# A change to a kernel

A Trainium2 kernel in raw Bass. Each change is traced through the code before it is run; then its result is given, and at the end why.

## The inputs

From the reference program:

~~~python
D_MODEL = 1024
BATCH = 1
SEQ = 256
DEPTH = 2
GRID_W = 64
CTX_LEN = 256
HEAD_DIM = 64
D_CONV = 512
CONV_K = 31
NA_HEADS = 8
NA_MAX_ROWS = 8
NA_COLS = 16
WA_HEADS = 8
WA_KV_HEADS = 2
WA_WINDOW = 128
WA_BLOCK = 128
ROPE_BASE = 10000.0
EPS = 1e-6
D_NA = NA_HEADS * HEAD_DIM
D_WA = WA_HEADS * HEAD_DIM
D_WA_KV = WA_KV_HEADS * HEAD_DIM
SPLIT_SIZES = (2 * D_CONV, D_CONV, D_NA, D_NA, D_NA, D_NA, D_WA, D_WA_KV, D_WA_KV, D_WA, 3 * D_MODEL)
D_IN = sum(SPLIT_SIZES)
SPLIT_POINTS = tuple(int(v) for v in np.cumsum(SPLIT_SIZES)[:-1])
SPLIT_STARTS = (0,) + SPLIT_POINTS
NSA_HEADS = 8
NSA_GROUPS = 2
CMP_BLOCK = 32
CMP_STRIDE = 16
CMP_HIDDEN = 256
SEL_BLOCK = 64
SEL_TOPK = 8
NSA_WINDOW = 512
SWA_HEADS = 8
SWA_GROUPS = 2
SWA_WINDOW = 128
FOX_HEADS = 8
FOX_GATE_BIAS = 3.0
Q_BLOCK = 128
REL_BUCKETS = 32
REL_MAX_DIST = 128
D_FF = 2816
N_BRANCH = 3
LN_EPS = 1e-5
DN_ALPHA = (2 * DEPTH) ** 0.25
DN_BETA = (8 * DEPTH) ** -0.25
W_A = NSA_HEADS * HEAD_DIM
def setup_inputs(seed=0):
    out = dict(first_inputs(seed))
    for name, value in second_inputs(seed + 1).items():
        if name != "x":
            out[name + "_2"] = value
    return out
def setup_inputs(seed=0):
    import zlib
    import numpy as np
    out = dict(_drawn_inputs(seed))
    spreads = {}
    factors = {'ctx': 3.548,
     'norm_g': 8.0,
     'b_ada': 5.718,
     'conv_b': 8.0,
     'cln_g': 8.0,
     'cln_b': 8.0,
     'na_q_norm': 8.0,
     'na_k_norm': 8.0,
     'na_rpb': 8.0,
     'wa_q_norm': 8.0,
     'wa_k_norm': 8.0,
     'wa_sink': 8.0,
     'cmp_pe_k_2': 8.0,
     'cmp_pe_v_2': 7.578,
     'cmp_k_w1_2': 3.358,
     'cmp_k_w2_2': 3.446,
     'swa_sinks_2': 8.0,
     'fox_b_f_2': 64.0,
     'b_gate_2': 64.0}
    for name, (base, spread) in spreads.items():
        noise = np.random.default_rng([zlib.crc32(name.encode()), seed]).standard_normal(out[name].shape)
        drawn = base * np.exp(spread * noise) if base else spread * noise
        out[name] = jnp.asarray(drawn.astype(out[name].dtype))
    for name, factor in factors.items():
        out[name] = (out[name] * factor).astype(out[name].dtype)
    return out
~~~

## The kernel

This version passes the check below. Parts that the changes do not touch are left out, as marked.

~~~python
from contextlib import ExitStack
import numpy as np
import concourse.bass as bass
from concourse import mybir
F32 = mybir.dt.float32
F32R = mybir.dt.float32r
ALU = mybir.AluOpType
ACT = mybir.ActivationFunctionType
AX = mybir.AxisListType
P = 128
D = 1024
KT = D // P
S = 256
DEPTH = 2
DH = 64
HEADS = 8
# ... lines 17 to 25 left out
NC_CMP = 15
CMP_T = 32
# ... lines 28 to 54 left out
    at, out = 0, {}
# ... lines 56 to 77 left out
        self.sem, self.n = sem, 0
def build(nc, wstream, xT, ctxT, cT, consts, vecs, rpb, rel, out):
    ctx = ExitStack()
    with ctx:
        names = {}
        def sb(name, shape, dt=F32, stack=ctx, side="left"):
# ... lines 84 to 86 left out
            return stack.enter_context(nc.sbuf_tensor(name, shape, dt, side=side))
        def count(name):
            return Count(ctx.enter_context(nc.semaphore(name)))
# ... lines 90 to 101 left out
        def const(name, rows=P):
            a, b = CONSTS[name]
            return cst[0:rows, a:b]
        def par(layer, name):
            a, b = VECS[name]
            return vec[:, layer, a:b]
# ... lines 108 to 113 left out
        step = count("step")
        read = count("read")
        mixed = count("mixed")
        gpart = count("gpart")
        hpart = count("hpart")
        lpart = count("lpart")
# ... lines 120 to 137 left out
        stored = count("stored")
        copied = count("copied")
        doubled = count("doubled")
# ... lines 141 to 146 left out
        values_taken = count("values_taken")
        values_turned = count("values_turned")
# ... lines 149 to 154 stand in the diff
        def load_ahead(sp, n):
            each_chunk(sp, min(n, CHUNKS + 1 - RING - g0[0]), lambda i, s: load_one(sp, i, s))
# ... lines 157 to 168 left out
        def round_half(act, c, i, half):
# ... lines 170 to 172 left out
            act.activation(w_hi[:, c % 2, h], ring[:, (c + 2 * i) % RING, h], ACT.Copy).then_inc(hi_done.sem, 1)
# ... lines 174 to 177 left out
        def rest_half(dve, c, i, half):
# ... lines 179 to 182 left out
            dve.tensor_tensor(w_lo[:, c % 2, h], ring[:, (c + 2 * i) % RING, h],
                              w_hi[:, c % 2, h].bitcast(F32), ALU.subtract).then_inc(split_done.sem, 1)
# ... lines 185 to 202 left out
        def acc(s, n, at=0):
# ... lines 204 to 232 left out
        def pe_side_by_side(pe, hi, lo, before, tok=S):
# ... lines 234 to 285 left out
                def _(sp):
                    for c in range(RING):
                        if c >= 2:
                            sp.wait_ge(landed[c % 2].sem, 16 * (c // 2))
                        sp.dma_start(ring[:, c, :], wstream[c]).then_inc(landed[c % 2].sem, 16)
                @block.scalar
                def _(act):
                    act.dma_start(c_in[:], cT).then_inc(loaded.sem, 16)
                    act.wait_ge(landed[0].sem, 16)
                    for half in range(2):
                        h = slice(half * HALF, (half + 1) * HALF)
                        act.activation(w_hi[:, 0, h], ring[:, 0, h], ACT.Copy).then_inc(hi_done.sem, 1)
                    act.wait_ge(loaded.sem, 16)
                    act.activation(c_in[:], c_in[:], ACT.Silu).then_inc(step.sem, 1)
                @block.vector
                def _(dve):
                    for half in range(2):
                        h = slice(half * HALF, (half + 1) * HALF)
                        dve.wait_ge(hi_done.sem, 1 + half)
                        dve.tensor_tensor(w_lo[:, 0, h], ring[:, 0, h], w_hi[:, 0, h].bitcast(F32),
                                          ALU.subtract).then_inc(split_done.sem, 1)
            step.n, loaded.n = 1, 16
        def condition(dve, c_both):
            c0 = conditioned.n
# ... lines 310 to 330 left out
        def mod_stage(mod, rows, tables):
            r0, lb, t0, m0 = rooted.n, loaded.n, rows_turned.n, modulated.n
            with nc.Block() as block:
                @block.sync
                def _(sp):
                    sp.wait_ge(read.sem, read.n + 2)
                    sp.dma_start(table, tables[2][:]).then_inc(loaded.sem, 16)
                    sp.wait_ge(loaded.sem, lb + 16)
                @block.tensor
                def _(pe):
                    turn_rows(pe, rows, 2 * KT, 0)
                    pe.matmul(psum[0:2 * HEADS, 2048:2048 + 511], tables[0][:], tables[1][:], start=True, stop=True
                              ).then_inc(read.sem, 1)
                @block.scalar
                def _(act):
                    inverse_root(act, psum[:, 1024:1024 + 2 * S], rs[:], eps_col, r0)
                    act.wait_ge(read.sem, read.n + 1)
                    act.activation(tables[2][:], psum[0:2 * HEADS, 2048:2048 + 511], ACT.Copy).then_inc(read.sem, 1)
                @block.vector
                def _(dve):
                    modulation(dve, mod[:, 0:2 * KT, :], par(0, "b_ada")[:, 0:2 * KT], 0, t0 + 1, m0)
                    for source, by, o in (("wa_sink", -1.0, "wa_minus_sink"), ("sinks", -1.0, "minus_sinks"),
                                          ("b_gate", 0.5, "half_b_gate")):
                        dve.tensor_scalar(vec[:, :, slice(*VECS[o])], vec[:, :, slice(*VECS[source])], by,
                                          None, ALU.mult)
                    scales_of(dve, 0, mod, m0 + 2)
# ... lines 357 to 361 left out
        def ada_stage(rows, scratch, tables):
            n = ADA_FIRST
            c0, q0, x_loaded = conditioned.n, squared.n, stored.n + 32
            squares = {5: range(2), 6: range(2, 5), 7: range(5, 8)}
            early = CONSTS["ones_conv"][0]
            with nc.Block() as block:
                @block.sync
                def _(sp):
                    for j in range(n):
                        load_one(sp, j // 2, j % 2)
                        if j == 0:
                            sp.dma_start(x[:, :, 0:S], xT).then_inc(stored.sem, 16)
                        if j == 1:
                            sp.dma_start(x[:, :, S:2 * S], ctxT).then_inc(stored.sem, 16)
                        if j == 2:
                            rel_sb, bucket, _tab = tables
                            sp.dma_start(cst[:, 0:early], consts[:, 0:early]).then_inc(loaded.sem, 16)
                            sp.dma_start(vec[:], vecs).then_inc(loaded.sem, 16)
                            sp.dma_start(rel_sb[:], rel).then_inc(loaded.sem, 16)
                            sp.dma_start(bucket[:], consts[0:32, N_RESIDENT:N_CONST]).then_inc(loaded.sem, 16)
                        if j == 4:
                            sp.dma_start(cst[:, early:], consts[:, early:N_RESIDENT]).then_inc(late_consts.sem, 16)
                @block.tensor
                def _(pe):
                    def sum_squares(k):
                        if k == 0:
                            pe.wait_ge(loaded.sem, loaded.n + 64)
                        pe.wait_ge(squared.sem, q0 + k + 1)
                        pe.matmul(psum[:, 1024:1024 + 2 * S], const("ones_model"), scratch(k), start=k == 0,
                                  stop=k == KT - 1)
                    pe.wait_ge(conditioned.sem, c0 + 2)
                    for j in range(n):
                        pe_acc(pe, j // 2, j % 2)
                        pe_stacked(pe, j // 2, j % 2, acc(j % 2, 256)[0:4], lambda k: c_both[:, k, :], True, True)
                        for k in squares.get(j - 1, ()):
                            sum_squares(k)
                    for k in squares[n - 1]:
                        sum_squares(k)
                @block.scalar
                def _(act):
                    act.preload_act_table_set(LN_AND_EXP)
                    for j in range(n):
                        i, s = j // 2, j % 2
                        round_next(act, i, s)
                        act.wait_ge(chunk_done.sem, g0[0] + s + 1 + 2 * i)
                        act.activation(columns(rows, 2 * i + s, 256), acc(s, 256)[0:4, :], ACT.Copy
                                       ).then_inc(acc_free.sem, 1)
                        if j == 5:
                            act.wait_ge(stored.sem, x_loaded)
                        for k in squares.get(j, ()):
                            act.activation(scratch(k), x[:, k, :], ACT.Square).then_inc(squared.sem, 1)
                @block.vector
                def _(dve):
                    condition(dve, c_both[:])
                    for j in range(n):
                        rest_next(dve, j // 2, j % 2)
# ... lines 418 to 423 left out
        def inverse_root(act, mean_square, rs, eps, done):
            act.activation(rs, mean_square, ACT.Ln, bias=eps).then_inc(rooted.sem, 1)
            act.wait_ge(rooted.sem, done + 1)
# ... lines 427 to 430 left out
        def model_norm(mod, scales, scratch):
            m0, u0, l0, s0 = mixed.n, upper.n, lower.n, scaled_x.n
            def act_steps(act):
                for k in range(KT):
                    act.wait_ge(scaled_x.sem, s0 + k + 1)
# ... lines 436 to 438 left out
                    o.then_inc(mixed.sem, 1)
                round_next(act, 0, 0)
            def pool_steps(pool):
                for k in range(KT):
                    pool.wait_ge(mixed.sem, m0 + k + 1)
# ... lines 444 to 459 left out
        class Moments:
            def __init__(self, order, mean_at, more=True):
# ... lines 462 to 464 left out
                self.total = x[:, KT - 1, S:]
                self.b, self.c0, self.q0, self.r0, self.p0 = step.n, centred.n, squared.n, rooted.n, partial.n
# ... lines 467 to 471 left out
            def add(self, dve, n):
                so_far = x[:, self.order[0], 0:S]
                if n > 1:
                    so_far = self.total
                    dve.wait_ge(partial.sem, self.p0 + n - 1)
                dve.tensor_tensor(self.total, so_far, x[:, self.order[n], 0:S], ALU.add).then_inc(partial.sem, 1)
# ... lines 478 to 487 stand in the diff
                    mm = pe.matmul(self.square, ones, x[:, k, S:], start=k == 0, stop=k == KT - 1)
                mm.then_inc(step.sem, 1)
                if self.more:
                    keep_awake(pe, 3, self.mean_at)
            def act(self, act, c):
# ... lines 493 to 498 left out
                for k in range(KT):
                    act.wait_ge(centred.sem, self.c0 + k + 1)
# ... lines 501 to 503 left out
            def dve(self, dve, c):
                dve.wait_ge(step.sem, self.b + 1)
                for k in range(KT):
                    dve.tensor_tensor(x[:, k, 0:S], x[:, k, 0:S], self.mean, ALU.subtract).then_inc(centred.sem, 1)
# ... lines 508 to 510 left out
        def layer_norm(layer, which):
            gains, biases = par(layer, f"ln{which}_g"), par(layer, f"ln{which}_b")
            r0, s0, u0, l0 = rooted.n, scaled_x.n, upper.n, lower.n
            c = g0[0] + 1
            def src(k):
                return x[:, k, 0:S]
            def act_steps(act):
                for k in range(KT):
                    act.wait_ge(scaled_x.sem, s0 + k + 1)
                    act.activation(x_hi[:, k, 0:S], src(k), ACT.Identity, bias=biases[:, k:k + 1]
                                   ).then_inc(upper.sem, 1)
                for k in range(KT):
                    act.wait_ge(lower.sem, l0 + k + 1)
                    act.activation(src(k), src(k), ACT.Identity, bias=biases[:, k:k + 1]).then_inc(affine.sem, 1)
# ... lines 525 to 739 left out
        def merge_stage(layer, branches, taps_left, y, sg, prod, op_hi, op_lo, tok, take_out, halves):
# ... lines 741 to 762 left out
            h0, t0, o0, ts0 = half_read.n, rows_turned.n, modulated.n, total_squares.n
# ... lines 764 to 784 left out
            b0, c0, q0, r0, s0, f0 = step.n, centred.n, squared.n, rooted.n, scaled_x.n, affine.n
# ... lines 786 to 816 left out
            with nc.Block() as block:
                @block.sync
                def _(sp):
                    if not later:
                        load_ahead(sp, n)
                        return
                    for j in range(n):
                        load_one(sp, j // 2, j % 2)
                        if j == own[first + ADA_LATER + 2]:
                            sp.wait_ge(modulated.sem, o0 + 4)
                            sp.dma_start(x[:, :, 0:S], xT).then_inc(stored.sem, 16)
                            sp.dma_start(x[:, :, S:2 * S], ctxT).then_inc(stored.sem, 16)
                @block.tensor
                def _(pe):
# ... lines 831 to 836 left out
                    for j, (kind, b, i) in enumerate(seq):
# ... lines 838 to 877 left out
                        if later and k in turns:
                            chunks, which = turns[k]
# ... lines 880 to 962 left out
                def _(dve):
# ... lines 964 to 968 left out
                    for j, (kind, b, i) in enumerate(seq):
# ... lines 970 to 975 left out
                        if later and k - 1 in turns:
                            chunks, which = turns[k - 1]
# ... lines 978 to 1077 left out
            def _(dve):
                dve.memset(eps_col, EPS)
                dve.memset(ln_eps_col, LN_EPS)
# ... lines 1081 to 1142 left out
        def glu_stage(layer, pads, glu_gate, tok, norm, na_bias):
            sets = tok // S
            n = GLU_CHUNKS
            lb, f0, p0 = loaded.n, parted.n, hpart.n
# ... lines 1147 to 1150 left out
                def _(sp):
                    if layer == 0:
                        sp.wait_ge(scaled_x.sem, scaled_x.n)
                    for a in range(2):
                        off = (layer * HEADS * 15 + 5 - a) * 31 + 15 - (GRID_W - 1)
                        sp.dma_start(na_bias[a * GRID_W:(a + 1) * GRID_W, raw:].rearrange("p (h r) -> p h r", h=HEADS),
                                     bass.AP(rpb.tensor, off, [[1, GRID_W], [15 * 31, HEADS], [1, RUN]])
                                     ).then_inc(loaded.sem, 16)
                    load_ahead(sp, n)
# ... lines 1160 to 1200 left out
                def _(pool):
                    norm.pool(pool)
                    for pad in pads:
                        pool.memset(pad[:, :, 0:PAD], 0.0)
                        pool.memset(pad[:, :, PAD + S:], 0.0)
# ... lines 1206 to 1237 left out
        class Conv:
# ... lines 1239 to 1247 left out
            def taps(self, dve, first, end):
                sets = self.tok // S
                for c in range(first, end):
                    ct, k = self.order[c]
                    src = self.pads[ct][:, 0:sets, k:k + S]
# ... lines 1253 to 1261 left out
        def qkv_stage(layer, tok, conv, nq, nk, nv, wq, wk, wv, tmp, st):
# ... lines 1263 to 1280 left out
            b, r0, w0, n0, t0, s0, f0, c0, d0 = (c.n for c in (
# ... lines 1282 to 1290 left out
                def _(sp):
                    for j in range(n):
                        load_one(sp, j // 2, j % 2)
                        if j == 6:
                            sp.wait_ge(finished.sem, c0 + 1)
                            for g, once in enumerate((slice(0, DH), slice(DH, P))):
                                for both in (slice(0, DH), slice(DH, P)):
                                    sp.dma_start(wk[both, g, :], wk_once[once, 0, :]).then_inc(doubled.sem, 16)
                    sp.wait_ge(doubled.sem, b0 + 64)
# ... lines 1300 to 1462 left out
                    def _(pe):
                        for t in range(a.length):
                            a.pe(pe, t)
                    @block.vector
                    def _(dve):
                        cuts = [conv.here + (conv.late - conv.here) * t // a.U for t in range(a.U + 1)]
                        for t in range(a.length):
                            a.dve(dve, t)
                            if t < a.U:
                                conv.taps(dve, cuts[t], cuts[t + 1])
                    @block.scalar
                    def _(act):
                        for t in range(a.length):
                            a.act_turned(act, t)
                            a.act_exp(act, t)
        for layer in range(DEPTH):
# ... lines 1479 to 1517 left out
        def ffn_stage(layer, norm, more=True, bias=None):
# ... lines 1519 to 1521 left out
            order = [(m + (5 if (g0[0] + up - 1) % 2 else 1)) % KT for m in range(KT)]
            moments = Moments(order, 512 * order[0] + S, more)
            d0, v0 = tile_done.n, updated.n
            r0, h0, l0, x0 = read.n, upper.n, lower.n, affine.n
            with ExitStack() as st:
# ... lines 1527 to 1541 left out
                with nc.Block() as block:
                    @block.sync
                    def _(sp):
                        if bias:
                            bias.sync(sp)
                        each_chunk(sp, min(up + down, CHUNKS - RING - g0[0]), lambda i, s: load_one(sp, i, s))
                    @block.tensor
                    def _(pe):
# ... lines 1550 to 1558 left out
                        def last_chunk(i, s):
# ... lines 1560 to 1562 left out
                            for m in order:
# ... lines 1564 to 1568 left out
                                mm.then_inc((chunk_done if m == order[-1] else tile_done).sem, 1)
# ... lines 1570 to 1594 left out
                    def _(act):
                        if norm:
                            norm.act(act)
                        def chunk(i, s):
# ... lines 1599 to 1602 left out
                            act.activation(gate[:, s, :], acc(s, S), ACT.Silu).then_inc(read.sem, 1)
# ... lines 1604 to 1611 left out
                    def _(dve):
                        if norm:
                            norm.dve(dve)
                        def chunk(i, s):
                            if not (norm and first(i, s)):
                                rest_next(dve, i, s)
                            dve.wait_ge(read.sem, r0 + s + 1 + 2 * i)
# ... lines 1619 to 1628 left out
                        for n, m in enumerate(order):
                            if n < KT - 1:
                                dve.wait_ge(tile_done.sem, d0 + n + 1)
                            else:
                                dve.wait_ge(chunk_done.sem, g0[0] + up + down)
                            o = dve.scalar_tensor_tensor(out=x[:, m, 0:S], in0=x[:, m, 0:S], scalar=DN_ALPHA,
                                                         in1=psum[:, 512 * m:512 * m + S], op0=ALU.mult, op1=ALU.add)
                            if n < KT - 1:
# ... lines 1637 to 1643 stand in the diff
                            rest_half(dve, g0[0] + up + down, 0, 0)
                        moments.dve(dve, g0[0] + up + down + 1)
                    @block.gpsimd
                    def _(pool):
                        def chunk(i, s):
                            j = 2 * i + s
                            pool.wait_ge(acc_free.sem, g0[0] + s + 1 + 2 * i)
                            pool.tensor_copy(h_hi[:, j, :], hid[:, s, :]).then_inc(upper.sem, 1)
                            pool.wait_ge(upper.sem, h0 + s + 1 + 2 * i)
                            pool.tensor_tensor(h_lo[:, j, :], hid[:, s, :], h_hi[:, j, :].bitcast(F32),
                                               ALU.subtract).then_inc(lower.sem, 1)
                        pairs_of(pool, chunk)
            read.n += up
# ... lines 1657 to 1661 left out
        def mix_stage(layer):
            with ExitStack() as st:
                kv_cmp, prod = x[:, 0:4, S:], x[:, 0:4, S:]
# ... lines 1665 to 1673 left out
                with ExitStack() as st2:
# ... lines 1675 to 1686 left out
                    fox_bias = [sb("fox_bias", [P, HEADS, P * (qt + 1)], stack=st, side="right") for qt in range(2)]
                    forget = Forget(layer, v_b, fox_bias, st)
# ... lines 1689 to 1704 left out
        def woven(steps, halves, extra=()):
            out, done = [], 0
# ... lines 1707 to 1713 left out
        def pe_half_columns(pe, j, half, hi, lo, kt, place, middle, before=None):
# ... lines 1715 to 1789 left out
        def attend_and_project(a, forget, plan):
            n = len(plan)
            u0, c0, d0 = upper.n, copied.n, doubled.n
# ... lines 1793 to 1799 left out
            with nc.Block() as block:
                @block.sync
                def _(sp):
                    for j in range(n):
                        load_one(sp, j // 2, j % 2)
                        if j == KEYS + 2:
                            forget.sync(sp)
                        if j == KEYS + 2:
                            sp.wait_ge(upper.sem, u0 + halves.index(KEYS) + 1)
                            sp.wait_ge(copied.sem, c0 + 2)
                            sp.wait_ge(acc_free.sem, g0[0] + KEYS + 1)
                            for part in plan[KEYS][1]:
                                t = part.bitcast(F32)
                                sp.dma_start(t[high, 0, :], t[low, 0, :]).then_inc(doubled.sem, 16)
                                sp.dma_start(t[low, 1, :], t[high, 1, :]).then_inc(doubled.sem, 16)
                    sp.wait_ge(doubled.sem, d0 + 64)
# ... lines 1816 to 1833 left out
                def _(act):
                    def take(j):
# ... lines 1836 to 1838 left out
                        if kind == "r":
                            act.activation(o, result(j)[:, :, 0:o.shape[2]], ACT.Copy).then_inc(acc_free.sem, 1)
                        elif kind == "kd":
                            for g, (r, done) in enumerate(((low, copied), (high, upper))):
                                act.activation(o[0][r, g, :], acc(j, S)[r], ACT.Copy).then_inc(done.sem, 1)
                        else:
                            act.activation(o[0], result(j), ACT.Copy, scale=scale).then_inc(upper.sem, 1)
                    def half_chunk(j, half):
                        if j and half == 0:
                            take(j - 1)
                        round_ahead(act, j, half)
# ... lines 1850 to 1855 stand in the diff
                        kind, o, scale = plan[j]
                        if kind == "kk":
                            dve.wait_ge(upper.sem, u0 + halves.index(j) + 1)
                            dve.scalar_tensor_tensor(out=o[1], in0=result(j), scalar=scale, in1=o[0].bitcast(F32),
                                                     op0=ALU.mult, op1=ALU.subtract).then_inc(acc_free.sem, 1)
                        elif kind == "kd":
                            dve.wait_ge(upper.sem, u0 + halves.index(j) + 1)
                            dve.wait_ge(copied.sem, c0 + 1)
                            for g, (r, done) in enumerate(((low, copied), (high, acc_free))):
                                dve.tensor_tensor(o[1][r, g, :], acc(j, S)[r], o[0][r, g, :].bitcast(F32),
                                                  ALU.subtract).then_inc(done.sem, 1)
# ... lines 1867 to 1881 left out
        def attend_and_merge(a, branches, y, sg, prod, bias, moments):
# ... lines 1883 to 1898 left out
            with nc.Block() as block:
                @block.sync
                def _(sp):
                    load_ahead(sp, n)
# ... lines 1903 to 1969 left out
                def _(dve):
# ... lines 1971 to 1975 left out
                    def take(j):
                        kind, b, i = seq[j]
                        if kind == "out":
                            xs = x[:, 2 * i:2 * i + 2, 0:S]
                            dve.wait_ge(chunk_done.sem, g0[0] + j + 1)
                            dve.scalar_tensor_tensor(out=xs, in0=xs, scalar=DN_ALPHA,
                                                     in1=acc(j, 2048 if i == 0 else 2 * S).rearrange(
                                                         "p (m t) -> p m t", m=2)[:, :, 0:S],
                                                     op0=ALU.mult, op1=ALU.add).then_inc(acc_free.sem, 1)
# ... lines 1985 to 1995 left out
                    def take_product(j, pieces):
# ... lines 1997 to 2011 left out
                        for piece in pieces if b else ():
# ... lines 2013 to 2018 left out
                            dve.tensor_tensor(dest, dest, prod[:, m, :], ALU.add).then_inc(added.sem, 1)
# ... lines 2020 to 2032 left out
                    for m in range(2):
                        xs = x[:, KT - 2 + m, 0:S]
                        dve.wait_ge(*((tile_done.sem, tile_done.n + 1), (chunk_done.sem, g0[0] + n))[m])
                        dve.scalar_tensor_tensor(out=xs, in0=xs, scalar=DN_ALPHA, in1=acc(n - 1, S, 512 * m),
                                                 op0=ALU.mult, op1=ALU.add).then_inc((updated, acc_free)[m].sem, 1)
# ... lines 2038 to 2050 left out
        def project_and_compress(layer, plan, norm, kkc, vc, v_b, gates, st):
            flat = sb("flat", [P, 4, CMP_T // 2, NC_CMP], stack=st)
            sb("half_line", [P, HALF_LINE], stack=st)
            both = sb("both", [P, 2, CMP_T // 2, P], F32R, stack=st)
            rows = sb("rows", [DH, 2, 256], stack=st)
            hidden = sb("hidden", [P, 4, 2 * NC_CMP], stack=st)
            W = 2 * NC_CMP
            VALUES, HIDDEN, KEYS = 2560, 3072, 3584
            n, m = len(plan) - 1, CMP_CHUNKS
            last = n + m
# ... lines 2061 to 2073 stand in the diff
                    def double(t, done):
                        sp.dma_start(t[high, 0:4:2], t[low, 0:4:2]).then_inc(done.sem, 16)
                        sp.dma_start(t[low, 1:4:2], t[high, 1:4:2]).then_inc(done.sem, 16)
                    for j in range(n + m + 1):
                        load_one(sp, j // 2, j % 2)
                        if j == 1:
                            sp.wait_ge(copied.sem, c0 + 1)
                            sp.wait_ge(acc_free.sem, g0[0] + 1)
                            double(kv_cmp, doubled)
                        if j == 3:
                            sp.wait_ge(upper.sem, u0 + 1)
                            sp.wait_ge(copied.sem, c0 + 3)
                            sp.wait_ge(acc_free.sem, g0[0] + 2)
                            for part in kk_sw:
                                double(part.bitcast(F32), stored)
                    sp.wait_ge(stored.sem, s0 + 64)
# ... lines 2090 to 2095 stand in the diff
                        pe.wait_ge(acc_free.sem, g0[0] + n + m)
                        for w in range(2):
                            for t in range(2):
                                at = HIDDEN + (2 * w + t) * W
                                mm = pe.matmul(psum[:, at:at + W], rows[:, w, t * P:t * P + P], const("fold", DH),
                                               start=True, stop=True)
                        mm.then_inc(step.sem, 1)
                    def second_layer():
                        pe.wait_ge(step.sem, b + 2)
                        for t in range(2):
                            mm = pe.matmul(psum[:, KEYS:KEYS + W], par(layer, "k_w2")[:, t * P:t * P + P],
                                           hidden[:, t, :], start=t == 0, stop=t == 1)
                        for g in range(2):
                            for t in range(2):
                                mm = pe.matmul(psum[0:NC_CMP, VALUES + g * DH:VALUES + (g + 1) * DH],
                                               hidden[:, 2 + t, g * NC_CMP:(g + 1) * NC_CMP],
                                               par(layer, "v_w2")[:, t * DH:t * DH + DH], start=t == 0, stop=t == 1)
                        mm.then_inc(step.sem, 1)
                    keep_awake(pe, 6, 1536)
                    for j, (kind, o, _) in enumerate(plan[:n]):
                        if kind == "r":
                            pe_rows(pe, j // 2, j % 2, S, 256)
                        elif j == 0:
# ... lines 2119 to 2127 stand in the diff
                    c = (g0[0] + last) % 2
                    for t in range(S // P):
# ... lines 2130 to 2140 left out
                            pe.matmul(o, lo, w_hi[:, c, w], start=False, stop=False)
                            mm = pe.matmul(o, hi, w_lo[:, c, w], start=False, stop=k == KT - 1)
# ... lines 2143 to 2161 stand in the diff
                        if kind == "r":
                            act.activation(o, a[:, :, 0:o.shape[2]], ACT.Copy).then_inc(acc_free.sem, 1)
                        elif kind == "st":
                            stack_upper(act, o, a, scale).then_inc(upper.sem, 1)
                        else:
                            t = o if kind == "kv" else o[0]
                            act.activation(t[low, 0:4:2], a[low], ACT.Copy).then_inc(copied.sem, 1)
                            act.activation(t[high, 1:4:2], a[high], ACT.Copy
# ... lines 2170 to 2188 left out
                    act.activation(kkc[0][:, :, 0:NC_CMP], psum[:, KEYS:KEYS + W].rearrange("p (g c) -> p g c", g=2),
                                   ACT.Copy).then_inc(step.sem, 1)
                    act.wait_ge(chunk_done.sem, g0[0] + last + 1)
                    act.activation(plan[n][1], acc(last % 2, 512).rearrange("p (m t) -> p m t", m=2), ACT.Copy
# ... lines 2193 to 2227 stand in the diff
                            if plan[j][0] == "st":
                                stack_lower(dve, o, result(j), scale).then_inc(acc_free.sem, 1)
                            else:
                                dve.wait_ge(copied.sem, c0 + 2)
                                for r, which, done in ((low, slice(0, 4, 2), copied), (high, slice(1, 4, 2), acc_free)):
# ... lines 2233 to 2239 stand in the diff
                    dve.tensor_copy(vc[:], psum[0:NC_CMP, VALUES:VALUES + 2 * DH].rearrange("p (g d) -> p g d", g=2)
                                    ).then_inc(step.sem, 1)
            upper.n += len(halves)
            copied.n += 3
# ... lines 2244 to 2250 stand in the diff
            used(n + m + 1)
        class Forget:
# ... lines 2253 to 2255 left out
            def after(part):
                return 2 * part + 1 if part < Forget.FIRST_HEAD else 13 + part
            def __init__(self, layer, v_b, fox_bias, st):
                self.layer, self.v_b, self.fox_bias = layer, v_b, fox_bias
                self.z = sb("z", [P, 2, 3 * 8], stack=st, side="right")
                self.lf = sb("lf", [P, 2, 2 * 8], stack=st, side="right")
# ... lines 2262 to 2269 stand in the diff
            def sync(self, sp):
                sp.wait_ge(step.sem, self.b + 10)
                sp.dma_start(c_table, self.c_rows).then_inc(rows_stored.sem, 16)
                sp.wait_ge(rows_stored.sem, self.w0 + 16)
                for qt in range(2):
                    nk = P * (qt + 1)
                    sp.dma_start(self.fox_bias[qt][:], bass.AP(c_table.tensor, 0, [[0, P], [S, HEADS], [1, nk]])
                                 ).then_inc(rows_spread.sem, 16)
            def dve(self, dve, part):
                b, z, lf = self.b, self.z, self.lf
                zz, neg, ab = z[:, :, 0:8], z[:, :, 8:16], z[:, :, 16:24]
                if part == 0:
                    dve.tensor_tensor(zz, self.v_b[:, :, 152:160], par(self.layer, "b_f").unsqueeze(1).to_broadcast(
                        [P, 2, 8]), ALU.add).then_inc(step.sem, 1)
# ... lines 2284 to 2286 left out
                    dve.scalar_tensor_tensor(out=ab, in0=neg, scalar=2.0, in1=zz, op0=ALU.mult, op1=ALU.subtract
                                             ).then_inc(step.sem, 1)
                if part == 2:
                    dve.wait_ge(step.sem, b + 5)
                    dve.tensor_tensor(lf[:, :, 0:8], neg, ab, ALU.subtract).then_inc(step.sem, 1)
                    dve.tensor_tensor(lf[:, :, 8:16], ab, neg, ALU.subtract).then_inc(step.sem, 1)
                if part == 4:
                    dve.wait_ge(step.sem, b + 8)
                    dve.tensor_copy(self.c_col[:], psum[:, self.SUMS:self.SUMS + 16].rearrange(
                        "p (t h) -> p t h", t=2)).then_inc(step.sem, 1)
                    dve.tensor_copy(self.c_rows, psum[0:HEADS, self.ROWS:self.ROWS + S]).then_inc(step.sem, 1)
                if part == self.FIRST_HEAD:
                    dve.wait_ge(step.sem, b + 9)
# ... lines 2300 to 2310 stand in the diff
                    act.wait_ge(step.sem, self.b + 3)
                    act.activation(ab, ab, ACT.Exp).then_inc(step.sem, 1)
                    act.wait_ge(step.sem, self.b + 4)
                    act.activation(ab, ab, ACT.Ln, bias=1.0).then_inc(step.sem, 1)
            def pe(self, pe, part):
                upto = const("upto")
                if part == 3:
                    pe.wait_ge(step.sem, self.b + 7)
                    at = self.SUMS
                    for qt in range(2):
                        for t in range(qt + 1):
                            mm = pe.matmul(psum[:, at + 8 * qt:at + 8 * qt + 8],
# ... lines 2323 to 2371 left out
        for layer in range(DEPTH):
# ... lines 2373 to 2378 left out
            def _(dve):
                dve.wait_ge(rooted.sem, rooted.n)
                for k in range(KT):
                    dve.scalar_tensor_tensor(out=x[:, k, 0:S], in0=x[:, k, 0:S], scalar=gains[:, k:k + 1],
                                             in1=rs[:, 0:S], op0=ALU.mult, op1=ALU.mult).then_inc(scaled_x.sem, 1)
            @block.scalar
            def _(act):
                for k in range(KT):
                    act.wait_ge(scaled_x.sem, scaled_x.n + k + 1)
                    act.activation(x[:, k, 0:S], x[:, k, 0:S], ACT.Identity, bias=biases[:, k:k + 1]
                                   ).then_inc(affine.sem, 1)
            @block.sync
            def _(sp):
                for k in range(KT):
                    sp.wait_ge(affine.sem, affine.n + k + 1)
                    sp.dma_start(out[:, k, :], x[:, k, 0:S]).then_inc(stored.sem, 16)
                sp.wait_ge(stored.sem, stored.n + 16 * KT)
# ... lines 2396 to 2434 left out
        at, main = n, 0
# ... lines 2436 to 2490 left out
        for name, src in (("na_q", "na_q_norm"), ("na_k", "na_k_norm"), ("wa_q", "wa_q_norm"), ("wa_k", "wa_k_norm")):
# ... lines 2492 to 2495 left out
        for name, src in (("pe_k", "cmp_pe_k_2"), ("pe_v", "cmp_pe_v_2")):
# ... lines 2497 to 2570 left out
~~~

## The check

Each version is built for the chip and then run in the instruction-level simulator with its race detector on. The run must end, and the outputs must be finite and agree with the reference within bounds. A version can fail by a data race, a semaphore race, a deadlock, NaN or inf, wrong values, a read of memory that it has not written, or a refusal by the build. The simulator fills memory that was never written with NaN and refuses most reads of bytes that still belong to an earlier tile.

## Change 1, to the kernel above

~~~diff
--- before.py
+++ after.py
@@ -149,6 +149,8 @@
         values_placed = count("values_placed")
         rows_stored = count("rows_stored")
         rows_spread = count("rows_spread")
+        values_flat = count("values_flat")
+        heads_biased = count("heads_biased")
         piece_done = count("piece_done")
         g0 = [0]
         half_empty = set()
@@ -478,10 +480,10 @@
             def pe(self, pe, last_ready):
                 ones = const("ones_model")
                 spare = 1536 + S
+                pe.wait_ge(*last_ready)
+                pe.matmul(self.mean, ones, x[:, self.order[-1], 0:S], start=True, stop=False)
                 pe.wait_ge(partial.sem, self.p0 + KT - 2)
-                pe.matmul(self.mean, ones, self.total, start=True, stop=False)
-                pe.wait_ge(*last_ready)
-                pe.matmul(self.mean, ones, x[:, self.order[-1], 0:S], start=False, stop=True).then_inc(step.sem, 1)
+                pe.matmul(self.mean, ones, self.total, start=False, stop=True).then_inc(step.sem, 1)
                 keep_awake(pe, 3, spare)
                 for k in range(KT):
                     pe.wait_ge(squared.sem, self.q0 + k + 1)
@@ -1637,7 +1639,7 @@
                                 o.then_inc(updated.sem, 1)
                             else:
                                 o.then_inc(acc_free.sem, down)
-                            for tile in {KT - 2: (n - 1, n), KT - 1: ()}.get(n, (n - 1,) if n > 1 else ()):
+                            for tile in (n - 1,) if n > 1 else ():
                                 dve.wait_ge(updated.sem, v0 + tile + 1)
                                 moments.add(dve, tile)
                         if more:
@@ -1850,6 +1852,9 @@
                     act.preload_act_table_set(LN_AND_EXP)
                     act_woven(act, a, items, forget.act, half_chunk)
                     take(n - 1)
+                @block.gpsimd
+                def _(pool):
+                    forget.pool(pool)
                 @block.vector
                 def _(dve):
                     def take(j):
@@ -2061,13 +2066,28 @@
             kv_cmp, kk_sw = plan[0][1], plan[1][1]
             low, high = slice(0, DH), slice(DH, P)
             u0, rb, hb, lb, b, gb = upper.n, read.n, hpart.n, lpart.n, step.n, gpart.n
-            c0, d0, s0 = copied.n, doubled.n, stored.n
+            c0, d0, s0, f0 = copied.n, doubled.n, stored.n, values_flat.n
             halves = [j for j, (kind, _, _) in enumerate(plan) if kind in ("kd", "kk", "st")]
             def result(j):
                 wide = 2 if j == 0 else 1
                 return acc(j % 2, 512 * wide).rearrange("p (m t) -> p m t", m=2)[:, :, 0:S]
             def o_of(w):
                 return psum[:, 1024 + 512 * w:1024 + 512 * w + 256]
+            def flatten(eng, which, done, before=None):
+                eng.wait_ge(doubled.sem, d0 + 32)
+                for w in which:
+                    pe_ = par(layer, "pe_k" if w < 2 else "pe_v")
+                    for a in range(2):
+                        r = slice(a * DH, a * DH + DH)
+                        for half in range(2):
+                            src = kv_cmp[r, w, :].rearrange("p (b t) -> p t b", t=16)
+                            src = src[:, a:16:2, half:half + NC_CMP]
+                            tp = slice(8 * half, 8 * half + 8)
+                            if before:
+                                eng.wait_ge(*before())
+                            eng.tensor_tensor(flat[r, w, tp, :], src,
+                                              pe_[r, tp].unsqueeze(2).to_broadcast([DH, 8, NC_CMP]), ALU.add
+                                              ).then_inc(done.sem, 1)
             with nc.Block() as block:
                 @block.sync
                 def _(sp):
@@ -2090,6 +2110,8 @@
                 @block.gpsimd
                 def _(pool):
                     pool.memset(both[:].bitcast(F32), 0.0).then_inc(gpart.sem, 1)
+                    earlier = iter([(gpart.sem, gb + 1)] + [(values_flat.sem, f0 + k) for k in range(1, 8)])
+                    flatten(pool, range(2, 4), values_flat, lambda: next(earlier))
                 @block.tensor
                 def _(pe):
                     def fold():
@@ -2119,9 +2141,10 @@
                             pe_side_by_side(pe, *model_operand(S), lambda k: norm.before(pe, k))
                         else:
                             pe_columns(pe, j // 2, j % 2, *model_operand(S), S)
-                    pe.wait_ge(lpart.sem, lb + 4)
                     for j in range(m):
                         w = j // 2
+                        if j % 2 == 0:
+                            pe.wait_ge(lpart.sem, lb + 2 * w + 2)
                         pe_stacked(pe, (n + j) // 2, (n + j) % 2, o_of(w), lambda k: both[:, w, KT * (j % 2) + k, :],
                                    j % 2 == 0, j % 2 == 1)
                     pe.wait_ge(acc_free.sem, g0[0] + n)
@@ -2143,19 +2166,21 @@
                     mm.then_inc(chunk_done.sem, 1)
                 @block.scalar
                 def _(act):
-                    def turn_round():
-                        for w in range(2):
-                            for g in range(2):
-                                act.activation(both[:, w, :, g * NC_CMP:(g + 1) * NC_CMP], flat[:, 2 * w + g, :, :],
-                                               ACT.Copy).then_inc(hpart.sem, 1)
+                    def turn_round(w):
+                        for g in range(2):
+                            act.activation(both[:, w, :, g * NC_CMP:(g + 1) * NC_CMP], flat[:, 2 * w + g, :, :],
+                                           ACT.Copy).then_inc(hpart.sem, 1)
                     norm.act(act)
                     for j, (kind, o, scale) in enumerate(plan[:n]):
                         if j:
                             round_next(act, j // 2, j % 2)
+                        if j == n - 2:
+                            act.wait_ge(read.sem, rb + 8)
+                            act.wait_ge(gpart.sem, gb + 1)
+                            turn_round(0)
                         if j == n - 1:
-                            act.wait_ge(read.sem, rb + 16)
-                            act.wait_ge(gpart.sem, gb + 1)
-                            turn_round()
+                            act.wait_ge(values_flat.sem, f0 + 8)
+                            turn_round(1)
                         act.wait_ge(chunk_done.sem, g0[0] + j + 1)
                         act.wait_ge(acc_free.sem, g0[0] + j)
                         a = result(j)
@@ -2193,35 +2218,23 @@
                                    ).then_inc(acc_free.sem, 1)
                 @block.vector
                 def _(dve):
-                    def flatten(which):
-                        dve.wait_ge(doubled.sem, d0 + 32)
-                        for w in which:
-                            pe_ = par(layer, "pe_k" if w < 2 else "pe_v")
-                            for a in range(2):
-                                r = slice(a * DH, a * DH + DH)
-                                for half in range(2):
-                                    src = kv_cmp[r, w, :].rearrange("p (b t) -> p t b", t=16)
-                                    src = src[:, a:16:2, half:half + NC_CMP]
-                                    tp = slice(8 * half, 8 * half + 8)
-                                    dve.tensor_tensor(flat[r, w, tp, :], src,
-                                                      pe_[r, tp].unsqueeze(2).to_broadcast([DH, 8, NC_CMP]), ALU.add
-                                                      ).then_inc(read.sem, 1)
-                    def lower_flat():
-                        for w in range(2):
-                            for g in range(2):
-                                dve.wait_ge(hpart.sem, hb + 2 * w + g + 1)
-                                dve.tensor_tensor(both[:, w, :, 32 + g * NC_CMP:32 + (g + 1) * NC_CMP],
-                                                  flat[:, 2 * w + g, :, :],
-                                                  both[:, w, :, g * NC_CMP:(g + 1) * NC_CMP].bitcast(F32),
-                                                  ALU.subtract).then_inc(lpart.sem, 1)
+                    def lower_flat(w):
+                        for g in range(2):
+                            dve.wait_ge(hpart.sem, hb + 2 * w + g + 1)
+                            dve.tensor_tensor(both[:, w, :, 32 + g * NC_CMP:32 + (g + 1) * NC_CMP],
+                                              flat[:, 2 * w + g, :, :],
+                                              both[:, w, :, g * NC_CMP:(g + 1) * NC_CMP].bitcast(F32),
+                                              ALU.subtract).then_inc(lpart.sem, 1)
                     norm.dve(dve)
                     for part in kkc:
                         dve.memset(part[:, :, NC_CMP:].bitcast(F32), 0.0)
                     for j in range(n + m + 1):
                         if j:
                             rest_next(dve, j // 2, j % 2)
-                        if j in (2, 3):
-                            flatten(range(2 * j - 4, 2 * j - 2))
+                        if j == 2:
+                            flatten(dve, range(2), read)
+                        if j == n - 2:
+                            lower_flat(0)
                         if j in halves:
                             _, o, scale = plan[j]
                             dve.wait_ge(upper.sem, u0 + halves.index(j) + 1)
@@ -2233,7 +2246,7 @@
                                     dve.tensor_tensor(o[1][r, which], result(j)[r], o[0][r, which].bitcast(F32),
                                                       ALU.subtract).then_inc(done.sem, 1)
                         if j == n - 1:
-                            lower_flat()
+                            lower_flat(1)
                     dve.wait_ge(step.sem, b + 4)
                     dve.tensor_tensor(kkc[1][:, :, 0:NC_CMP], psum[:, KEYS:KEYS + W].rearrange("p (g c) -> p g c", g=2),
                                       kkc[0][:, :, 0:NC_CMP].bitcast(F32), ALU.subtract).then_inc(step.sem, 1)
@@ -2244,7 +2257,8 @@
             doubled.n += 32
             stored.n += 64
             gpart.n += 1
-            read.n += 16
+            read.n += 8
+            values_flat.n += 8
             hpart.n += 4
             lpart.n += 4
             step.n += 6
@@ -2262,8 +2276,10 @@
                 self.c_col = sb("c_col", [P, 2, 8], stack=st, side="right")
                 self.c_rows = const("cos", HEADS)
                 self.b, self.m0, self.w0, self.s0 = step.n, mixed.n, rows_stored.n, rows_spread.n
+                self.h0 = heads_biased.n
                 step.n += 10
-                mixed.n += 2 * HEADS
+                mixed.n += HEADS
+                heads_biased.n += 8
                 rows_stored.n += 16
                 rows_spread.n += 32
             SUMS, ROWS = 3584, 3840
@@ -2300,11 +2316,21 @@
                     dve.wait_ge(rows_spread.sem, self.s0 + 32)
                 if part >= self.FIRST_HEAD:
                     h = part - self.FIRST_HEAD
-                    for qt in range(2):
-                        o = self.fox_bias[qt][:, h, :]
-                        dve.scalar_tensor_tensor(out=o, in0=o, scalar=self.c_col[:, qt, h:h + 1],
-                                                 in1=const("causal") if qt else const("causal")[:, P:2 * P],
-                                                 op0=ALU.add, op1=ALU.add).then_inc(mixed.sem, 1)
+                    o = self.fox_bias[0][:, h, :]
+                    dve.scalar_tensor_tensor(out=o, in0=o, scalar=self.c_col[:, 0, h:h + 1],
+                                             in1=const("causal")[:, P:2 * P], op0=ALU.add, op1=ALU.add
+                                             ).then_inc(mixed.sem, 1)
+            def pool(self, pool):
+                pool.wait_ge(step.sem, self.b + 10)
+                pool.wait_ge(rows_spread.sem, self.s0 + 32)
+                for part in range(4):
+                    h = slice(2 * part, 2 * part + 2)
+                    o = self.fox_bias[1][:, h, :]
+                    pool.tensor_tensor(o, o, self.c_col[:, 1, h].unsqueeze(2).to_broadcast([P, 2, S]), ALU.add
+                                       ).then_inc(heads_biased.sem, 1)
+                    pool.wait_ge(heads_biased.sem, self.h0 + 2 * part + 1)
+                    pool.tensor_tensor(o, o, const("causal").unsqueeze(1).to_broadcast([P, 2, S]), ALU.add
+                                       ).then_inc(heads_biased.sem, 1)
             def act(self, act, part):
                 ab = self.z[:, :, 16:24]
                 if part == 1:
~~~

### Trace

1. The hunks, in order.
 - Two counts, `values_flat` and `heads_biased`, are added.
 - `Moments.pe`: the mean group now multiplies `x[:, self.order[-1], 0:S]` first and `self.total` second. The `step` increment stays on the second matmul.
 - `ffn_stage`: partial sums become tile n-1 for every n > 1. The special cases for n=6 and n=7 go.
 - `attend_and_project`: a gpsimd body calls `forget.pool`.
 - `project_and_compress`: `flatten` becomes shared, and Pool takes w=2,3 under `values_flat`. DVE keeps w=0,1 under `read`.
 - PE waits for `lpart` per w. `turn_round` and `lower_flat` are split between j==n-2 and j==n-1.
 - Counters: `read.n += 8`, `values_flat.n += 8`.
 - `Forget`: DVE keeps `fox_bias[0]`, and Pool does `fox_bias[1]` in four pairs of heads. `mixed.n` grows by 8 and `heads_biased.n` by 8.

2. Does the new tile schedule still give KT-2 = 6 partial sums? The old one added tile 1 at n=2, up to tile 4 at n=5, then 5 and 6 at n=6, and none at n=7. The new one adds tile 1 at n=2, tile 5 at n=6 and tile 6 at n=7. Both make six increments of `partial`, and PE waits for `self.p0 + KT - 2`. At n=7 the wait is `v0 + 7`. `updated` gets seven increments, one for each n below 7, all issued earlier on DVE. The last `o` carries `acc_free` and is issued before that add, so nothing circles.

3. Is `start=True` now on data or a bank that is not ready? `last_ready` comes from the update of `order[-1]`, so the first operand has been written. In `ffn_stage` the mean sits at `512 * order[0] + S`, in bank order[0], which DVE read at n=0. The Trainium skill's PSUM page says the VectorE queue is strict FIFO, and the final update comes after that read. While PE writes the bank, DVE may run `moments.add(6)`, whose three operands are all slices of `x` in SBUF. No bank collision arises. The total's bytes are guarded by the `partial` wait just before the second matmul.

4. Could `self.total` be overwritten before it is read? It is `x[:, KT - 1, S:]`, which is later square scratch. The squares follow `centred`, and `Moments.dve` begins with `dve.wait_ge(step.sem, self.b + 1)`. The increment is now on the matmul that reads the total, so the order holds. The second matmul has `start=False, stop=True`, into the same columns the first one set. For the use in `attend_and_merge`, the lines that make the partial sums are left out. The six-sum requirement and the meaning of `last_ready` are unaltered there.

5. Pool's `flatten`, by hand. The memset of `both` increments `gpart`. The eight trips are w=2,3 × a=0,1 × half=0,1. `earlier` holds one `gpart` entry and `f0+1` to `f0+7`, eight in all, so `next` never runs out. Trip 1 waits for gb+1, trip 2 for f0+1, and trip 8 for f0+7. The total is f0+8, matching `values_flat.n += 8`.

6. Who writes what Pool reads? `kv_cmp` halves come from ScalarE copies, then from the two doubling DMAs. The DMAs are issued after `copied` c0+1 and `acc_free` g0+1. Pool waits for `doubled` d0+32, the full count of both, which also covers the ScalarE halves. `par(layer, "pe_v")` is in `vec`, loaded in an earlier stage. All operands start at partition 0 or 64 together, lie in SBUF, and have shape [64, 8, 15]. The slice `half:half + NC_CMP` ends at 16 of 16. The step-0 broadcast is on a source only. GpSimd may do tensor_tensor, and no PSUM operand appears.

7. Do DVE and Pool touch the same bytes of `flat`? DVE writes flat[:, 0:2] and Pool flat[:, 2:4], which are disjoint. DVE's two w make eight increments of `read`, and ScalarE waits for rb+8, matching `read.n += 8`.

8. Does j==n-2 come early enough to deadlock? The earlier code flattened at DVE j=3 and turned at j=n-1 after rb+16. ScalarE could only pass that if n-1 ≥ 3, because DVE's `rest_next` for j=3 needs ScalarE's `round_next` for j=3. So n ≥ 4 and n-2 ≥ 2.
 - Tightest case, n=4: ScalarE at j=2 does `round_next`, then waits for rb+8. DVE at j=2 does `rest_next`, `flatten`, then `lower_flat(0)`, in that printed order. The flatten needs only `doubled`, from work at j=0. ScalarE passes, turns w=0, and DVE gets hb+1 and hb+2.
 - At j=3 ScalarE waits for f0+8. Pool depends only on `doubled` and its own increments. ScalarE turns w=1 before taking result 3, while DVE calls `lower_flat(1)` after the `halves` branch, whose `upper` comes later on ScalarE. Both advance.

9. Are the bytes of `both` ordered? ScalarE waits for `gpart` gb+1 before its first turn, so the zero fill is ordered ahead of it. DVE's remainder waits for `hpart` hb+2w+g+1: hb+1, hb+2, hb+3, hb+4. `lpart` reaches lb+2 after w=0 and lb+4 after w=1. PE waits for lb+2 at j=0 and lb+4 at j=2, where w=1. The pieces for j=1 and j=3 reuse the same w. During PE's reads of both[:, 0], the other engines may write both[:, 1], which is other bytes. DVE's read of its own `flat` values is ordered through ScalarE's rb+8 wait and `hpart`. For w=1, Pool's writes reach DVE through f0+8 and `hpart`. The outputs are PSUM columns 1024 and 1536, as before.

10. `Forget.pool`: are c_col and the bias rows ready? Pool waits for `step` b+10. DVE copies `c_col` and then `c_rows`, two successive increments, and the printed wait at FIRST_HEAD is b+9. The b+10 is the same wait `Forget.sync` uses, and it covers `c_col`. `rows_spread` s0+32 is the full count of the two spreading DMAs.

11. Pool arithmetic and counts. For part 0, heads 0:2, the first add reaches h0+1, is waited for, and the second reaches h0+2. Part 1 waits for h0+3 and part 3 for h0+7; the end is h0+8. Each second add reads bytes its predecessor wrote, behind a completion wait. The Trainium skill's GPSIMD page requires such a wait only across cores. Shapes are [P, 2, 256] on every operand: c_col[:, 1, h] is [P, 2] and `causal` is 256 wide. The old `(o + c) + causal` order is kept, so the values agree.

12. Do DVE and Pool collide in the bias? DVE writes `fox_bias[0]` only, still after rows_spread, and Pool writes `fox_bias[1]` only. `c_col` and `causal` are read by both. DVE makes one `mixed` increment for each of eight heads, which equals `mixed.n += HEADS`. The readers of fox_bias are left out, as is any use of `self.m0` there. The printed lines place the work inside one `nc.Block()` of `attend_and_project`, which ends before the merge stage's block begins. A second gpsimd body in the left-out tail of that block cannot be excluded.

13. Weighing. No printed line shows a missing order, a wrong count or an illegal operand. The riskiest new access is PE's earlier start on both[:, 0] while w=1 is unfinished. It is closed by `pe.wait_ge(lpart.sem, lb + 2 * w + 2)` and the disjoint w index. Next is Pool's read of `kv_cmp`, closed by `eng.wait_ge(doubled.sem, d0 + 32)`. The remaining risk lies in left-out consumers of `mixed` or `read`. The forecast is a pass.

Verdict before the run: it passes the check (chance of passing: 86 in 100).

### Result

The version passed the check. It also gave the right result on a Trainium2 chip.

## Why change 1 passed

A near version failed with a data race:

~~~text
RaceCondition: Serialization hazard (Pool instruction with Q7 core 4 writing SBUF partitions 64-79 then Pool instruction with Q7 core 0 writing SBUF partitions 64-79): the earlier instruction is Pool instruction #108 and engine Pool is only synchronized with Pool instructions through #107 when the current instruction issues; two Q7 cores both reading, or both writing, the same 16 SBUF partitions at the same time can corrupt data and hang the Pool engine (seen on trn2 hardware). Make the Pool engine wait for the earlier instruction's completion before it issues the current one.
Earlier instruction:
[cut]
~~~

From that version to this one:

~~~diff
--- before.py
+++ after.py
@@ -2074,5 +2074,5 @@
             def o_of(w):
                 return psum[:, 1024 + 512 * w:1024 + 512 * w + 256]
-            def flatten(eng, which, done):
+            def flatten(eng, which, done, before=None):
                 eng.wait_ge(doubled.sem, d0 + 32)
                 for w in which:
@@ -2084,4 +2084,6 @@
                             src = src[:, a:16:2, half:half + NC_CMP]
                             tp = slice(8 * half, 8 * half + 8)
+                            if before:
+                                eng.wait_ge(*before())
                             eng.tensor_tensor(flat[r, w, tp, :], src,
                                               pe_[r, tp].unsqueeze(2).to_broadcast([DH, 8, NC_CMP]), ALU.add
@@ -2109,5 +2111,6 @@
                 def _(pool):
                     pool.memset(both[:].bitcast(F32), 0.0).then_inc(gpart.sem, 1)
-                    flatten(pool, range(2, 4), values_flat)
+                    earlier = iter([(gpart.sem, gb + 1)] + [(values_flat.sem, f0 + k) for k in range(1, 8)])
+                    flatten(pool, range(2, 4), values_flat, lambda: next(earlier))
                 @block.tensor
                 def _(pe):
~~~

The place most likely to break is Pool's first `flatten` trips straight after `pool.memset(both[:].bitcast(F32), 0.0)`. The memset covers 128 partitions from start 0, so core 4 writes partitions 64-79. The trips with a=1 take `r = slice(64, 128)`, so their start is 64 and core 0 writes 64-79.

The rule comes from the message: two Q7 cores writing the same 16 partitions at once can corrupt data and hang Pool, although `both` and `flat` are different tensors. Program order on Pool does not separate them; the Trainium skill's page "GPSIMD Engine Reference" also says consecutive Pool instructions are no barrier between cores.

The near version's `flatten` waited only for `doubled`, which says nothing about the memset. Its message names core 4, then core 0, on partitions 64-79. The lines that differ touch only this gpsimd body, where only the memset reaches core 4 and only an a=1 trip puts core 0 on 64-79, so #108 is the memset and the later one an a=1 trip.

Here `eng.wait_ge(*before())` makes the first trip wait for `(gpart.sem, gb + 1)`, the memset's own increment. Later trips wait for f0+1 to f0+7. Those add caution: a=0 puts cores 0-3 on 0-63 and a=1 puts them on 64-127, so no two cores share 16 partitions. `Forget.pool` starts at 0 throughout, with 128 partitions.

The trace in hindsight. The forecast was right. Step 5 came nearest: it quoted the `gpart` entry and recounted the eight waits correctly, but only to show that `next` does not run out. It did not ask why Pool must wait for its own memset, so the riskiest pair, memset then a=1 trip, went unnamed; step 13 ranked PE's earlier start and the `doubled` wait instead. Step 11 spoke of Pool waits across cores, but only for `Forget.pool`. Step 8's n ≥ 4 rests on the left-out bodies of `round_next` and `rest_next`, step 4 partly on left-out merge lines, step 12 on the left-out readers of the bias. The pass settles, for the run, the doubts about consumers of `mixed` and `read`.

To carry over. When work moves to Pool, map each neighbouring instruction's Q7 cores from its operand's start partition; where a full-height instruction is followed by one starting at 64, check for a wait on the first one's completion, even if the tensors differ.
